# A change to a kernel

A Trainium2 kernel in Tile. Each change is traced through the code before it is run; then its result is given, and at the end why.

## The inputs

From the reference program:

~~~python
D_MODEL = 2048
BATCH = 1
SEQ = 256
DEPTH = 1
N_MIXERS = 2
N_META = 16
CONV_WIDTH = 31
HEAD_DIM = 64
N_HEADS = D_MODEL // HEAD_DIM
N_KV_HEADS = N_HEADS // 8
GROUP = N_HEADS // N_KV_HEADS
WINDOW = 128
BLOCK = 128
N_BUCKETS = 32
MAX_DISTANCE = 128
D_FF = ((8 * D_MODEL + 3 * 256 - 1) // (3 * 256)) * 256
QKV_WIDTH = (N_HEADS + 2 * N_KV_HEADS) * HEAD_DIM
RMS_EPS = 1e-6
LN_EPS = 1e-5
NEG_INF = -1e30
CHUNK = 64
CONV_WIDTH_2 = 1024
CONV_K = 3
SGU_WIDTH = 1024
SGU_HEADS = 8
SGU_HEAD_DIM = SGU_WIDTH // SGU_HEADS
SGU_BLOCK = 128
N_BRANCH = 2
IN_COLS = 3 * CONV_WIDTH_2 + 2 * SGU_WIDTH + N_BRANCH * D_MODEL
N_GROUPS = 4
EXPERTS_PER_GROUP = 4
N_EXPERTS = N_GROUPS * EXPERTS_PER_GROUP
TOP_K_INNER = 2
D_EXPERT = D_MODEL // 4
EPS = 1e-6
_drawn_inputs = setup_inputs
def setup_inputs(seed=0):
    out = dict(first_inputs(seed))
    for name, value in second_inputs(seed + 1).items():
        if name != "x":
            out[name + "_2"] = value
    return out
def setup_inputs(seed=0):
    import zlib
    import numpy as np
    out = dict(_drawn_inputs(seed))
    spreads = {}
    factors = {'norm_ffn_post': 3.191,
     'norm_mix_g_2': 3.529,
     'sgu_ln_g_2': 8.0,
     'sgu_ln_b_2': 29.941,
     'sgu_b_s_2': 6.987,
     'norm_ffn_g_2': 4.716,
     'b_router_group_2': 4.571,
     'b_router_expert_2': 64.0,
     'norm_final_g_2': 7.892}
    for name, (base, spread) in spreads.items():
        noise = np.random.default_rng([zlib.crc32(name.encode()), seed]).standard_normal(out[name].shape)
        drawn = base * np.exp(spread * noise) if base else spread * noise
        out[name] = jnp.asarray(drawn.astype(out[name].dtype))
    for name, factor in factors.items():
        out[name] = (out[name] * factor).astype(out[name].dtype)
    return out
~~~

## The kernel

This version passes the check below. Parts that the changes do not touch are left out, as marked.

~~~python
from collections import deque
from contextlib import ExitStack
import concourse.bass as bass
import concourse.tile as tile
from concourse import mybir
F32 = mybir.dt.float32
F32R = mybir.dt.float32r
BF16 = mybir.dt.bfloat16
I32 = mybir.dt.int32
ACT = mybir.ActivationFunctionType
OP = mybir.AluOpType
AX = mybir.AxisListType.X
P = 128
D = 2048
KB = D // P
T = 256
META = 16
N0 = T + META
TAPS = 31
LEFT = TAPS - 1 - META
SHIFT = 48
FB = 44
FH = 24
CB = 8
NE = 16
CAP = 64
OFF = 1000
VECS = [("b_in", 32), ("w_dw", TAPS * KB), ("b_dw", KB), ("ln_g", KB), ("ln_b", KB), ("b_out", KB),
        ("mix_pre", KB), ("mix_post", KB), ("ffn_pre", KB), ("ffn_post", KB), ("mix_2", KB),
        ("ffn_2", KB), ("final", KB), ("conv_w", 24)]
VOFF, NV = {}, 0
for _name, _n in VECS:
    VOFF[_name] = NV
    NV += _n
RAW_BUFS, HI_BUFS, LO_BUFS = 4, 5, 4
FILL_GU, FILL_DOWN, FILL_GATHER = 0.5, 0.5, 0.1
FILL_LAST = 0.3
LEAD, TURN, LATE, ON_PE = 3, 15, 4, 27
PE_TAPS = {k: 1 for k in range(7, 14)}
MOE_HI, MOE_LO = 4, 3
class Stream:
    def __init__(self, nc, raw, parts, order):
        self.nc, self.raw, self.parts, self.order = nc, raw, parts, order
        self.ahead, self.limit = (HI_BUFS, LO_BUFS), 2 * len(order)
        self.loaded = self.n_high = self.n_low = self.pos = 0
        self.raws, self.highs, self.lows = {}, {}, {}
    def load(self, upto):
        while self.loaded < min(upto, len(self.order)):
            t = self.raw.tile([P, 2048], F32, tag="raw", name=f"raw{self.loaded}")
            self.nc.sync.dma_start(out=t, in_=self.order[self.loaded][0])
            self.raws[self.loaded] = t
            self.loaded += 1
    def source(self, half):
        i, s = divmod(half, 2)
        self.load(i + 1)
        return self.raws[i][:, s * 1024 : (s + 1) * 1024]
    def high_to(self, halves):
        while self.n_high < halves:
            hi = self.parts.tile([P, 1024], F32R, tag="hi", bufs=HI_BUFS, name=f"hi{self.n_high}")
            self.nc.scalar.copy(hi, self.source(self.n_high))
            self.highs[self.n_high] = hi
            self.n_high += 1
    def low_to(self, halves):
        while self.n_low < halves:
            i, s = divmod(self.n_low, 2)
            eng = self.nc.gpsimd if self.order[i][1] else self.nc.vector
            lo = self.parts.tile([P, 1024], F32R, tag="lo", bufs=LO_BUFS, name=f"lo{self.n_low}")
            eng.tensor_tensor(lo, self.source(self.n_low), self.highs[self.n_low].bitcast(F32), OP.subtract)
            self.lows[self.n_low] = lo
            self.n_low += 1
            if s == 1:
                del self.raws[i]
                self.load(i + 1 + RAW_BUFS)
    def split_to(self, half, back=0):
        self.high_to(min(half + self.ahead[0] - back, self.limit))
        self.low_to(min(half + self.ahead[1] - back, self.limit))
    def take(self, half, back=0):
        self.split_to(half, back)
        return self.highs.pop(half), self.lows.pop(half)
    def half(self):
        self.pos += 1
        return self.take(self.pos - 1)
    def two_halves(self):
        self.pos += 2
        return [self.take(self.pos - 2 + n, n) for n in range(2)]
class Later:
    def __init__(self):
        self.waiting, self.begun = deque(), []
    def add(self, gen, mark=None):
        self.waiting.append((gen, mark))
    def step(self, begin=True):
        if self.waiting and begin:
            self.begun.append(self.waiting.popleft())
        self.begun = [x for x in self.begun if next(x[0], StopIteration) is not StopIteration]
    def drain(self):
        while self.waiting or self.begun:
            self.step()
    def clear(self, mark):
        while any(m == mark for _, m in (*self.waiting, *self.begun)):
            self.step()
def network(ctx, tc, a, out):
    nc = tc.nc
    ctx.enter_context(tc.manual_schedule())
    pool = lambda name, bufs=1, c=ctx, **kw: c.enter_context(tc.tile_pool(name=name, bufs=bufs, reuse_waits="tile", **kw))
    psum = pool("psum", space=bass.MemoryType.PSUM)
    bank = [psum.tile([P, 512], F32, name=f"bank{i}") for i in range(8)]
    const = pool("const")
    raw = pool("raw", RAW_BUFS)
    parts = pool("parts")
    tmp = pool("tmp", 2)
    tw = pool("tw", 5)
    later = Later()
    order = []
    for j in range(0, KB, 2):
        seq = [(j, 0), (j, 1), (j + 1, 0), (j + 1, 1)]
        order += [(a["cw_in"][jj, c], True) for jj, c in seq]
    order += [(a["cw_out"][g, c], g == 0 and c < 2) for g in range(2) for c in range(8)]
    for f0, f1 in ((0, FH), (FH, FB)):
        order += [(a["gu"][g, c], False) for g in range(f0 // 4, f1 // 4) for c in range(8)]
# ... lines 120 to 130 left out
    def mm(o, l, r, start, stop):
        nc.tensor.matmul(o, l, r, start=start, stop=stop, skip_group_check=True)
    def turn(o, x, n=P):
        nc.tensor.transpose(o, x, idt[:n, :n])
    def three(o, w, x, first, last):
        (wh, wl), (xh, xl) = w, x
        mm(o, wh, xh, first, False)
        mm(o, wh, xl, False, False)
        mm(o, wl, xh, False, last)
    x0 = const.tile([P, KB, N0], F32, name="x0")
    vec = const.tile([P, NV], F32, name="vec")
# ... lines 142 to 147 left out
    V = lambda name, i: vec[:, VOFF[name] + i : VOFF[name] + i + 1]
    ones = const.tile([P, P], F32, name="ones")
    nc.vector.memset(ones, 1.0 / D)
    eps6, eps5 = const.tile([P, 1], F32, name="eps6"), const.tile([P, 1], F32, name="eps5")
    nc.vector.memset(eps6, 1e-6)
    nc.vector.memset(eps5, 1e-5)
    const.tile([P, SHIFT - 8], F32, name="shift")
    aH = const.tile([P, KB, N0], F32R, name="aH")
    aL = const.tile([P, KB, N0], F32R, name="aL")
    y = const.tile([P, KB, T], F32, name="y")
    acc = const.tile([P, 2, T], F32, name="acc")
    rb = const.tile([P, T], F32, name="rb")
    xH, xL = ([t[:].rearrange("p a t -> p (a t)")[:, k * T : (k + 1) * T] for k in range(KB)] for t in (aH, aL))
    xs = list(zip(xH, xL))
    def two_parts(hi, lo, x):
        nc.scalar.copy(hi, x)
        nc.vector.tensor_tensor(lo, x, hi.bitcast(F32), OP.subtract)
    def rsqrt(r, v, eps):
        nc.scalar.activation(r, v, ACT.Sqrt, bias=eps)
        nc.vector.reciprocal(r, r)
    def to_all(r, o):
        for th in range(2):
            mm(o[:, th * P : (th + 1) * P], r[:, th : th + 1].to_broadcast([P, P]), idt, th == 0, True)
# ... lines 171 to 174 left out
    for k in range(0, KB, 2):
        sq, more = (tA.tile([P, N0], F32, tag=f"sq0{n}", bufs=3, name=f"sq0_{k + n}") for n in range(2))
# ... lines 177 to 183 left out
    r0 = wA.tile([P, N0], F32, name="r0")
# ... lines 185 to 187 left out
    ramp = const.tile([P, P], F32, name="ramp")
    nc.gpsimd.iota(ramp, pattern=[[1, P]], base=0, channel_multiplier=-1, allow_small_or_imprecise_dtypes=True)
    glu = [wA.tile([P, LEFT + N0], F32, name=f"glu{i}") for i in range(3)]
    for g in glu:
        nc.gpsimd.memset(g[:, :LEFT], 0.0)
    def normed(k):
        u = tA.tile([P, N0], F32, tag="u0", bufs=3, name=f"u0_{k}")
        nc.vector.scalar_tensor_tensor(u, x0[:, k, :], V("mix_pre", k), r0, OP.mult, OP.mult)
        yield
        nc.scalar.copy(aH[:, k, :], u)
        yield
        nc.vector.tensor_tensor(aL[:, k, :], u, aH[:, k, :].bitcast(F32), OP.subtract)
    dw = y
    accs = wA.tile([P, T], F32, name="accs")
    cen = wA.tile([P, T], F32, name="cen")
    idt = const.tile([P, P], F32, name="idt")
    const.tile([P, 88], F32, name="level")
    on_pe = range(TAPS - ON_PE, TAPS)
    diag = wA.tile([P, len(on_pe), P], F32, name="diag")
    neg = wA.tile([P, P], F32, name="neg")
    ahead = Later()
    for k in range(KB):
        ahead.add(normed(k))
    def conv_in(j, c):
        pa, pg = bank[2 * (j % 2)][:, :N0], bank[2 * (j % 2) + 1][:, :N0]
        for s in range(2):
            hi, lo = stream.half()
            for kk in range(4):
                k = c * 8 + s * 4 + kk
                if j == 0:
                    ahead.step()
                for n, o in enumerate((pa, pg)):
                    sl = slice((2 * kk + n) * P, (2 * kk + n + 1) * P)
                    three(o, (hi[:, sl], lo[:, sl]), (aH[:, k, :], aL[:, k, :]), k == 0, k == KB - 1)
    def gated(j):
        pa, pg = bank[2 * (j % 2)][:, :N0], bank[2 * (j % 2) + 1][:, :N0]
        sg = tA.tile([P, N0], F32, tag="sg", name=f"sg{j}")
        nc.scalar.activation(sg, pg, ACT.Sigmoid, bias=V("b_in", KB + j))
        nc.vector.scalar_tensor_tensor(glu[j % 3][:, LEFT:], pa, V("b_in", j), sg, OP.add, OP.mult)
    early = [wA.tile([P, T], F32, name=f"early{n}") for n in range(2)]
    def tap(j, t):
        end = TAPS - PE_TAPS.get(j, 0)
        ta, gl = bank[4 + j % 2][:, :T], glu[j % 3][:, t : t + T]
        nc.vector.scalar_tensor_tensor(dw[:, j, :] if t == end - 1 else ta, gl, V("w_dw", j * TAPS + t), early[j % 2] if t == 1 else ta, OP.mult, OP.add)
    def taps(j, upto):
        p, gl = early[j % 2], glu[j % 3]
        nc.scalar.activation(p, gl[:, :T], ACT.Identity, scale=V("w_dw", j * TAPS), bias=V("b_dw", j))
        one = deque((j, t) for t in range(1, upto))
        two = deque((j - 1, t) for t in range(TURN, TAPS - PE_TAPS.get(j - 1, 0)) if j)
        for _ in range(min(LEAD, len(two))):
            tap(*two.popleft())
        while one or two:
            for x in (one, two):
                if x:
                    tap(*x.popleft())
    def taps_on_pe(j):
        o = bank[6][:, T:]
        for i, t in enumerate(range(TAPS - PE_TAPS[j], TAPS)):
            mm(o, diags[j][:, i, :], glu[j % 3][:, t : t + T], i == 0, False)
        mm(o, neg, cen, False, True)
        moved[j] = tA.tile([P, T], F32, tag="moved", name=f"moved{j}")
        nc.scalar.copy(moved[j], o)
    def diag_of(j):
        diags[j] = tA.tile([P, max(PE_TAPS.values()), P], F32, tag="diag", name=f"diag{j}")
        for i, t in enumerate(range(TAPS - PE_TAPS[j], TAPS)):
            nc.scalar.activation(diags[j][:, i, :], idt, ACT.Copy, scale=V("w_dw", j * TAPS + t))
    diags, moved = {}, {}
    HEAD = 4
    pc = bank[6][:, :T]
    means, squares = bank[7][:, 4:8], bank[7][:, :4]
    def token_sums(o, t, first, last):
        for th in range(2):
            mm(o[:, 2 * th : 2 * th + 2], t[:, th * P : (th + 1) * P], ones[:, :2], first and th == 0, last)
    def summed(k, eng):
        if k == HEAD:
            eng.tensor_copy(accs, dw[:, k, :])
        else:
            eng.tensor_tensor(accs, accs, dw[:, k, :], OP.add)
        sq = tA.tile([P, T], F32, tag="sq", name=f"sq{k}")
        nc.scalar.activation(sq, dw[:, k, :], ACT.Square)
        return sq
    def conv_stats(k):
        if k < 0:
            return []
        if k < HEAD:
            if k:
                nc.gpsimd.tensor_tensor(cen, cen if k > 1 else dw[:, 0, :], dw[:, k, :], OP.add)
            return []
        if k == HEAD:
            mm(pc, ones, cen, True, True)
            nc.scalar.activation(cen, pc, ACT.Copy, scale=float(KB / HEAD))
        return centred(k)
    def centred(b):
        nc.gpsimd.tensor_tensor(dw[:, b, :], dw[:, b, :], moved.pop(b, cen), OP.add if b in PE_TAPS else OP.subtract)
        return [(b, summed(b, nc.gpsimd))]
    def add_squares(got):
        for b, sq in got:
            token_sums(squares, sq, b == HEAD, False)
    for _ in range(4):
        ahead.step()
    for j in range(2):
        for c in range(2):
            conv_in(j, c)
        gated(j)
        taps(j, TURN)
    nc.vector.tensor_scalar(idt, ramp, 0.0, None, OP.is_equal)
    nc.vector.tensor_scalar(neg, idt, -1.0, None, OP.mult)
    got, got_head = [], []
    for j in range(2, KB):
# ... lines 297 to 307 left out
        if j >= KB - 5:
            for i, t in enumerate(on_pe):
                if i % 4 == j - (KB - 5):
                    nc.scalar.activation(diag[:, i, :], idt, ACT.Copy, scale=V("w_dw", (KB - 1) * TAPS + t))
        if j < KB - 1:
            taps(j, TURN if j < KB - 2 else LATE)
# ... lines 314 to 318 left out
    while any(rests):
        for r in rests:
            if r:
                j, n, t = r.popleft()
                o, start = sums[j, n], (j, n, t) in ((jb, 1, LATE + 1), (jl, 0, 1))
                nc.vector.scalar_tensor_tensor(o if r or n else dw[:, j, :], glu[j % 3][:, t : t + T], V("w_dw", j * TAPS + t),
                                               (cen if n else early[j % 2]) if start else o, OP.mult, OP.subtract if n and start else OP.add)
    nc.vector.tensor_tensor(dw[:, jb, :], dw[:, jb, :], sums[jb, 1], OP.add)
    last = bank[0][:, :T]
    for i, t in enumerate(on_pe):
        mm(last, diag[:, i, :], glu[jl % 3][:, t : t + T], i == 0, False)
        if i == 8:
            add_squares(got)
            got = conv_stats(KB - 3)
    mm(last, neg, cen, False, True)
    add_squares(got)
    token_sums(means, accs, False, False)
    nc.vector.tensor_tensor(dw[:, jl, :], dw[:, jl, :], last, OP.add)
    for k in (jb, jl):
        sq = tA.tile([P, T], F32, tag="sq", name=f"sq{k}")
# ... lines 339 to 341 left out
    mn, d2, rs = (wA.tile([P, 2], F32, name=n) for n in ("mn", "d2", "rs"))
    mean, rstd = bank[2][:, :T], bank[3][:, :T]
    nc.vector.tensor_copy(mn, means[:, ::2])
    nc.vector.tensor_tensor(d2, mn, mn, OP.mult)
    nc.vector.tensor_tensor(d2, squares[:, ::2], d2, OP.subtract)
    nc.scalar.activation(rs, d2, ACT.Sqrt, bias=eps5)
    to_all(mn, mean)
    over = lambda k: nc.vector.tensor_tensor(dw[:, k, :], dw[:, k, :], mean, OP.subtract)
    over(0)
    nc.vector.reciprocal(rs, rs)
    to_all(rs, rstd)
    nc.scalar.preload_act_table(ACT.Silu)
    def ln_silu(k):
        u = tA.tile([P, T], F32, tag="u1", bufs=3, name=f"u1_{k}")
        if k:
            over(k)
        nc.vector.tensor_tensor(u, dw[:, k, :], rstd, OP.mult)
        yield
        nc.scalar.activation(u, u, ACT.Silu, bias=V("ln_b", k), scale=V("ln_g", k))
        nc.scalar.copy(xH[k], u)
        yield
        nc.vector.tensor_tensor(xL[k], u, xH[k].bitcast(F32), OP.subtract)
    side = [1]
    def region(s, i):
        return bank[4 * s + i // 2][:, (i % 2) * T : (i % 2 + 1) * T]
    AHEAD = 3
    def take_side():
        s = side[0]
        side[0] ^= 1
        later.clear(s)
        return s
    def next_half():
        for x in (later, ahead):
            x.step()
        got = stream.half()
        for x in (later, ahead):
            x.step(False)
        return got
    def eight(n_chunks, operand, evac, width=1, pre=None, at=None, eager=False, between=None):
        s = take_side()
        done = lambda u: later.add(evac(u, *[region(s, u * width + n) for n in range(width)]), s)
        if pre is not None:
            for k in range(2 * n_chunks):
                ahead.add(pre(k))
            for k in range(2 * AHEAD):
                ahead.step(k % 2 == 0)
        for c in range(n_chunks):
            if c == n_chunks - 3:
                later.drain()
            if pre is not None and c == n_chunks - 1:
                ahead.drain()
            if c < n_chunks - 1:
                for n in range(2):
                    hi, lo = next_half()
                    if c or pre is None:
                        for i in range(8):
                            sl = slice(i * P, (i + 1) * P)
                            three(region(s, i), (hi[:, sl], lo[:, sl]), operand(2 * c + n, i), c == 0 and n == 0 and i % 2 == 0, False)
                        continue
                    for x in range(2):
                        for i in range(8):
                            sl = slice(i * P, (i + 1) * P)
                            xh, xl = operand(n, i)
                            if x == 0:
                                mm(region(s, i), hi[:, sl], xh, n == 0 and i % 2 == 0, False)
                                mm(region(s, i), lo[:, sl], xh, False, False)
                            else:
                                mm(region(s, i), hi[:, sl], xl, False, False)
            else:
                w = stream.two_halves()
                for begin in (True, False) * 2:
                    later.step(begin)
                for i in range(8):
                    for n, (hi, lo) in enumerate(w):
                        sl = slice(i * P, (i + 1) * P)
                        three(region(s, i), (hi[:, sl], lo[:, sl]), operand(2 * c + n, i), False, n == 1)
                    if eager and i % 2:
                        for u in range((i - 1) // width, i // width + 1):
                            done(u)
                            later.step()
                        if between is not None:
                            between(i)
            if at is not None:
                at(c, s)
        if not eager:
            for u in range(8 // width):
                done(u)
    plain = lambda k, i: xs[k]
    def stage(f):
        f()
        return
        yield
    lone = [const.tile([P, T], F32, name=f"lone{n}") for n in range(2)]
    count = [0]
    def square_to(o):
        if o % 8 == 0:
            return acc[:, o // 8, :]
        if o >= KB - 2:
            return lone[o - KB + 2]
        count[0] += 1
        return tmp.tile([P, T], F32, tag="sq", name=f"sq_{count[0]}")
    def add_square(sq, o, gpsimd=False):
        if o % 8 and o < KB - 2:
            n = o // 8
            (nc.gpsimd if n or gpsimd else nc.vector).tensor_tensor(acc[:, n, :], acc[:, n, :], sq, OP.add)
    def h_squares(k):
        yield
        if k == 0:
            nc.scalar.activation(acc, h[:, k : k + 2, :], ACT.Square)
            return
        count[0] += 1
        sq = tmp.tile([P, 2, T], F32, tag="sq2", bufs=1, name=f"sqb_{count[0]}")
        nc.scalar.activation(sq, h[:, k : k + 2, :], ACT.Square)
        yield
        nc.vector.tensor_tensor(acc, acc, sq, OP.add)
    def total(ps, halves):
        for n in range(halves):
            mm(ps, ones, acc[:, n, :], n == 0, n == halves - 1)
    def residual(gain, r, nxt):
        def pre(k):
            t = tw.tile([P, T], F32, tag="t", name=f"res{gain}{k}")
            nc.vector.scalar_tensor_tensor(t, y[:, k, :], V(gain, k), r, OP.mult, OP.mult)
            nc.vector.tensor_tensor(h[:, k, :], h[:, k, :], t, OP.add)
            yield
            nc.scalar.activation(xH[k], h[:, k, :], ACT.Copy, scale=V(nxt, k))
            yield
            nc.vector.scalar_tensor_tensor(xL[k], h[:, k, :], V(nxt, k), xH[k].bitcast(F32), OP.mult, OP.subtract)
        return pre
    def natural_sums(o, halves, more=()):
        terms = [acc[:, n, :] for n in range(halves)] + list(more)
        for n, t in enumerate(terms):
            for th in range(2):
                mm(o[:, 2 * th : 2 * th + 2], t[:, th * P : (th + 1) * P], ones[:, :2], th == 0 and n == 0, n == len(terms) - 1)
    def evac_co(g):
        def f(u, ps):
            o = g * 8 + u
            nc.vector.tensor_scalar(y[:, o, :], ps, V("b_out", o), None, OP.add)
            yield
            sq = square_to(o)
            nc.scalar.activation(sq, y[:, o, :], ACT.Square)
            yield
            add_square(sq, o)
        return f
    for g in range(2):
        eight(8, plain, evac_co(g), pre=ln_silu if g == 0 else None, eager=g == 1)
        if g == 0:
            nc.scalar.preload_act_table(ACT.Sqrt)
    later.drain()
    rp, rn = (const.tile([P, 2], F32, name=n) for n in ("rp", "rn"))
    o = bank[4 * (side[0] ^ 1)]
    natural_sums(o[:, T:], 2, lone)
    rsqrt(rp, o[:, T : T + 4 : 2], eps6)
    to_all(rp, o[:, :T])
    to_ffn = residual("mix_post", o[:, :T], "ffn_pre")
    ctxA.close()
    ctxC = ctx.enter_context(ExitStack())
    wC = pool("wC", c=ctxC)
    wC.tile([P, SHIFT], F32, name="shiftC")
    hidH = wC.tile([P, FH, T], F32R, name="hidH")
    hidL = wC.tile([P, FH, T], F32R, name="hidL")
    rf = wC.tile([P, T], F32, name="rf")
    rfs = wC.tile([P, 2], F32, name="rfs")
    parked = [wC.tile([P, T], F32, name=f"parked{n}") for n in range(2)]
    def ffn_stat(s):
        yield
        for n in range(2):
            nc.scalar.copy(parked[n], region(s, n))
        yield
        o = bank[4 * s]
# ... lines 511 to 517 left out
        to_all(rn, o[:, :T])
        nc.scalar.copy(rf, o[:, :T])
    for part, (f0, f1) in enumerate(((0, FH), (FH, FB))):
        for g in range(f0 // 4, f1 // 4):
            def evac_gu(u, pg, pu, g=g, f0=f0):
                f = g * 4 - f0 + u
                if g == 0 and u == 0:
                    pg, pu = parked
                t = tw.tile([P, T], F32, tag="t", name=f"gt{g}_{u}")
# ... lines 527 to 531 left out
                yield
                nc.scalar.copy(hidH[:, f, :], t)
                yield
                nc.vector.tensor_tensor(hidL[:, f, :], t, hidH[:, f, :].bitcast(F32), OP.subtract)
            if g == 0:
                def mark_h(c, s):
                    if c == 7:
                        for k in range(0, KB, 2):
                            later.add(h_squares(k))
                        later.add(ffn_stat(s))
                        later.add(stage(lambda: None))
                eight(8, plain, evac_gu, 2, pre=to_ffn, at=mark_h)
            else:
                eight(8, plain, evac_gu, 2)
        for g in range(2):
            def evac_dn(u, ps, g=g, part=part):
                o = g * 8 + u
                if part == 0:
                    yield
                    nc.scalar.copy(y[:, o, :], ps)
                    return
                nc.vector.tensor_tensor(y[:, o, :], ps, y[:, o, :], OP.add)
                yield
                sq = square_to(o)
                nc.scalar.activation(sq, y[:, o, :], ACT.Square)
                yield
                add_square(sq, o)
            eight((f1 - f0) // 2, lambda k, i: (hidH[:, k, :], hidL[:, k, :]), evac_dn, eager=part == 1 and g == 1)
            if part == 1 and g == 0:
                nc.scalar.preload_act_table(ACT.Sqrt)
    later.drain()
    o = bank[4 * (side[0] ^ 1)]
    natural_sums(o[:, T:], 2, lone)
    nc.vector.tensor_tensor(rp, o[:, T : T + 4 : 2], rfs, OP.add)
    nc.scalar.activation(rp, rp, ACT.Sqrt)
    nc.vector.reciprocal(rp, rp)
    to_all(rp, o[:, :T])
    to_proj = residual("ffn_post", o[:, :T], "mix_2")
    ctxC.close()
    ctxD = ctx.enter_context(ExitStack())
    wD = pool("wD", c=ctxD)
    wD.tile([P, SHIFT], F32, name="shiftD")
    yH = wD.tile([P, 2 * CB, T], F32R, name="yH")
    yL = wD.tile([P, 2 * CB, T], F32R, name="yL")
    y2 = wD.tile([P, KB, T], F32, name="y2")
    flat = lambda t, i, n: t[:, i : i + n, :].rearrange("p a t -> p (a t)")
    lng, lnb, convz, zu = flat(y, 0, 4), flat(y, 4, 4), y[:, 8:16, :], y2[:, 0:8, :]
    vn = flat(y2, 8, 8).rearrange("p (h c) -> p h c", h=2)
    sig = lambda o: (y if o < KB else y2)[:, o % KB, :]
    r2 = wD.tile([P, T], F32, name="r2")
    r2s = wD.tile([P, T], F32, name="r2s")
    wsT = wD.tile([P, 8, P], F32, name="wsT")
    bsb = wD.tile([P, 8, P], F32, name="bsb")
    row = lambda ap, n: bass.AP(tensor=ap.tensor, offset=ap.offset, ap=[[0, P], [1, n]])
    nc.gpsimd.dma_start(out=bsb.rearrange("p h i -> p (h i)"), in_=row(a["sgu_bs"], 1024))
    nc.gpsimd.dma_start(out=wsT, in_=a["wsT"])
    nc.gpsimd.memset(wsT[64:, :, :64], 0.0)
    zp = [wD.tile([P, T + 2], F32, name=f"zp{i}") for i in range(2)]
    for z in zp:
        nc.gpsimd.memset(z[:, :2], 0.0)
    wr = const.tile([P, KB, 20], F32, name="wr")
    br = const.tile([P, 20], F32, name="br")
    nc.gpsimd.dma_start(out=wr, in_=a["wr"])
    nc.gpsimd.dma_start(out=br, in_=row(a["br"], 20))
    for k in range(KB):
        nc.gpsimd.tensor_tensor(wr[:, k, :], wr[:, k, :], V("ffn_2", k).to_broadcast([P, 20]), OP.mult)
    before, onesb = const.tile([P, P], BF16, name="before"), const.tile([P, P], BF16, name="onesb")
    fold = const.tile([P, P], F32, name="fold")
    slot_row, slot_col = const.tile([P, CAP], F32, name="slot_row"), const.tile([P, 1], F32, name="slot_col")
    falling = const.tile([P, 4], F32, name="falling")
    iota = lambda t, pattern, base, up: nc.gpsimd.iota(t, pattern=pattern, base=base, channel_multiplier=up, allow_small_or_imprecise_dtypes=True)
    nc.gpsimd.memset(onesb, 1.0)
    nc.gpsimd.memset(fold, 0.0)
    iota(slot_row, [[1, CAP]], -OFF, 0)
    iota(falling, [[-1, 4]], 4, 0)
    for half in (slice(0, 64), slice(64, P)):
        iota(slot_col[half, :], [[0, 1]], -OFF, 1)
    s = take_side()
    for k in range(KB):
        ahead.add(to_proj(k))
    for k in range(2 * AHEAD):
        ahead.step(k % 2 == 0)
    for c in range(8):
        for n in range(2):
            hi, lo = next_half()
            k = 2 * c + n
            for th in range(2):
                sl = slice(th * P, (th + 1) * P)
                for w, x in ((hi, xH), (hi, xL), (lo, xH)):
                    for q in range(2):
                        mm(bank[4 * s + 2 * th + q], x[k][:, sl], w[:, q * 512 : (q + 1) * 512], k == 0 and w is hi and x is xH, k == KB - 1 and w is lo)
    nc.gpsimd.dma_start(out=lng, in_=row(a["sgu_g"], 1024))
    nc.gpsimd.dma_start(out=lnb, in_=row(a["sgu_b"], 1024))
    def proj_stat():
        yield
        nc.scalar.copy(vn[:, 0, :512], bank[4 * s])
        yield
        o = bank[4 * s]
# ... lines 630 to 635 left out
        to_all(rn, o[:, :T])
        nc.scalar.copy(r2, o[:, :T])
        yield
        nc.gpsimd.tensor_tensor(r2s, r2, r2, OP.mult)
    st6, mv = wD.tile([P, 2, 2, 6], F32, name="st6"), wD.tile([P, 2, 2], F32, name="mv")
    sd = wD.tile([P, 2], F32, name="sd")
    def v_norm():
        for th in range(2):
            yield
            for q in range(2):
                to = vn[:, th, q * 512 : (q + 1) * 512]
                nc.scalar.activation(to, bank[4 * s + 2 * th + q] if th or q else to, ACT.Gelu_apprx_tanh, scale=rn[:, th : th + 1])
            yield
            for q in range(2):
                nc.vector.bn_stats(st6[:, th, q, :], vn[:, th, q * 512 : (q + 1) * 512])
            nc.vector.bn_aggr(mv[:, th, :], st6[:, th])
        yield
        nc.scalar.activation(sd, mv[:, :, 1], ACT.Sqrt, bias=eps6)
        nc.scalar.preload_act_table(ACT.Gelu_apprx_tanh)
        yield
        nc.vector.reciprocal(sd, sd)
        for th in range(2):
            nc.vector.tensor_scalar(vn[:, th, :], vn[:, th, :], mv[:, th, 0:1], sd[:, th : th + 1], OP.subtract, OP.mult)
            yield
            yield
        for t, op in ((lng, OP.mult), (lnb, OP.add)):
            for th in range(2):
                nc.vector.tensor_tensor(vn[:, th, :], vn[:, th, :], t, op)
                yield
                yield
    for k in range(0, KB, 2):
        later.add(h_squares(k))
    later.add(proj_stat())
    later.add(v_norm(), s)
    for g in range(2):
        def evac_ch(u, pc_, ph, g=g):
            j = g * 4 + u
            t = tw.tile([P, T], F32, tag="t", name=f"ct{j}")
            nc.vector.tensor_tensor(t, pc_, r2s, OP.mult)
            z, o = zp[j % 2], convz[:, j, :]
            nc.vector.tensor_tensor(z[:, 2:], ph, t, OP.mult)
            yield
            yield
            nc.vector.tensor_scalar(o, z[:, :T], V("conv_w", j * 3), None, OP.mult)
            for t in (1, 2):
                nc.vector.scalar_tensor_tensor(o, z[:, t : t + T], V("conv_w", j * 3 + t), o, OP.mult, OP.add)
        eight(8, plain, evac_ch, 2)
    def evac_b(i, ps):
        t = tw.tile([P, T], F32, tag="t", name=f"bt{i}")
        nc.vector.tensor_tensor(t, ps, convz[:, i, :], OP.mult)
        nc.vector.tensor_tensor(t, t, r2, OP.mult)
        yield
        nc.scalar.copy(yH[:, i, :], t)
        yield
        nc.vector.tensor_tensor(yL[:, i, :], t, yH[:, i, :].bitcast(F32), OP.subtract)
    eight(8, plain, evac_b)
    nc.vector.tensor_scalar(before, ramp, 0.0, None, OP.is_gt)
    for half in (slice(0, 64), slice(64, P)):
        nc.vector.tensor_copy(fold[half, :64], idt[half, half])
    def evac_u(i, ps):
        nc.vector.tensor_tensor(zu[:, i, :], ps, r2, OP.mult)
        yield
        nc.scalar.activation(zu[:, i, :], zu[:, i, :], ACT.Gelu_apprx_tanh)
    eight(8, plain, evac_u)
    def mixed(hd, o):
        t = tw.tile([P, T], F32, tag="t", name=f"vm{hd}")
        nc.vector.tensor_tensor(t.rearrange("p (n i) -> p n i", n=2), o.rearrange("p (n i) -> p n i", n=2),
                                bsb[:, hd, None, :].to_broadcast([P, 2, P]), OP.add)
        nc.vector.tensor_tensor(t, t, zu[:, hd, :], OP.mult)
        yield
        nc.scalar.copy(yH[:, CB + hd, :], t)
        yield
        nc.vector.tensor_tensor(yL[:, CB + hd, :], t, yH[:, CB + hd, :].bitcast(F32), OP.subtract)
    for g in range(4):
        def evac_g(i, ps, g=g):
            o = g * 8 + i
            nc.vector.tensor_tensor(sig(o), ps, r2, OP.mult)
            yield
            nc.scalar.activation(sig(o), sig(o), ACT.Sigmoid)
        def mixing(c, s):
            if c == 5:
                for hd in range(8):
                    o = region(s ^ 1, hd)
                    for n in range(2):
                        mm(o[:, n * P : (n + 1) * P], vn[:, n, hd * P : (hd + 1) * P], wsT[:, hd, :], hd % 2 == 0 and n == 0, True)
                    later.add(mixed(hd, o), s ^ 1)
        eight(8, plain, evac_g, at=mixing if g == 0 else None)
    for g in range(4):
        def evac_up(u, p1, p2, g=g):
            o = g * 4 + u
            t, t2 = (tw.tile([P, T], F32, tag="t", name=f"up{o}_{n}") for n in range(2))
            nc.vector.tensor_tensor(t, p1, sig(o), OP.mult)
            nc.vector.tensor_tensor(t2, p2, sig(KB + o), OP.mult)
            nc.vector.tensor_tensor(t, t, t2, OP.add)
            yield
            nc.scalar.copy(xH[o], t)
            yield
            nc.vector.tensor_tensor(xL[o], t, xH[o].bitcast(F32), OP.subtract)
        eight(4, lambda k, i: (yH[:, (i % 2) * CB + k, :], yL[:, (i % 2) * CB + k, :]), evac_up, 2)
    ctxE = ctx.enter_context(ExitStack())
    def evac_o(g):
        def f(u, ps):
            o = g * 8 + u
            nc.vector.tensor_tensor(h[:, o, :], h[:, o, :], ps, OP.add)
            yield
            sq = square_to(o)
            nc.scalar.activation(sq, h[:, o, :], ACT.Square)
            yield
            add_square(sq, o)
            yield
            nc.scalar.activation(y[:, o, :], h[:, o, :], ACT.Copy, scale=V("ffn_2", o))
        return f
    eight(8, plain, evac_o(0))
    nc.scalar.preload_act_table(ACT.Sqrt)
# ... lines 750 to 752 left out
    tH, tL = ([wE.tile([P, 2, 512], F32R, name=f"t{x}{q}") for q in range(4)] for x in "HL")
    small = lambda shape, name: wE.tile([P] + shape, F32, name=name)
    other = [bank[4 * (side[0] ^ 1) + i] for i in range(4)]
    lp = other[0][:20, :T]
    def router(k):
        mm(lp, wr[:, k, :], h[:, k, :], k == 0, k == KB - 1)
    def natural(q, banks):
        todo = []
        for th in range(2):
            o = banks[th]
            for n in range(4):
                turn(o[:, n * P : (n + 1) * P], y[:, 4 * q + n, th * P : (th + 1) * P])
            hi, lo = tH[q][:, th, :], tL[q][:, th, :]
            nc.scalar.copy(hi, o)
            todo.append(lambda hi=hi, lo=lo, o=o: nc.vector.tensor_tensor(lo, o, hi.bitcast(F32), OP.subtract))
        return todo
    def on_the_way(c, s):
        if c >= 4 and c < 7:
            for k in range((c - 4) * 3, min(8, (c - 3) * 3)):
                router(k)
        if c in (3, 4):
            for f in natural(c - 3, other[1:3] if c == 3 else [other[3], other[1]]):
                f()
    def router_behind(i):
        for k in (i + 5, i + 6):
            if 8 <= k:
                router(k)
    eight(8, plain, evac_o(1), at=on_the_way, eager=True, between=router_behind)
    later.drain()
    mine = [bank[4 * (side[0] ^ 1) + i] for i in range(4)]
    pr = mine[0]
    for k in range(14, KB):
        router(k)
    rn3 = small([2], "rn3")
    lt = wE.tile([20, T], F32, name="lt")
    natural_sums(pr, 2, lone)
    nc.scalar.copy(lt, lp)
    nc.scalar.activation(rn3, pr[:, 0:4:2], ACT.Sqrt, bias=eps6)
    nc.scalar.preload_act_table(ACT.Exp)
# ... lines 792 to 800 left out
    low2 = natural(2, [other[2], other[3]])
    low3 = natural(3, mine[2:4])
    rows = lambda t: t.rearrange("p a t e -> p (a t) e")
    bc = lambda t, n: t[:, :, None].to_broadcast([P, n, 4])
    lgr, lge = rows(lg), rows(lg[:, 1:])
    m1, top1, eq1, oh1 = small([10], "m1"), small([10], "top1"), small([10, 4], "eq1"), small([10, 4], "oh1")
    m2, top2, eq2, oh2 = small([8], "m2"), small([8], "top2"), small([8, 4], "eq2"), small([8, 4], "oh2")
    def first_of(x, m, eq, top, oh, n):
        nc.vector.tensor_reduce(m, x, AX, OP.max)
        nc.vector.tensor_tensor(eq, x, bc(m, n), OP.is_equal)
        nc.vector.tensor_tensor(eq, eq, falling[:, None, :].to_broadcast([P, n, 4]), OP.mult)
        nc.vector.tensor_reduce(top, eq, AX, OP.max)
        nc.vector.tensor_tensor(oh, eq, bc(top, n), OP.is_equal)
# ... lines 814 to 816 left out
    nc.vector.scalar_tensor_tensor(rest, oh1[:, 2:], -3.0e38, lge, OP.mult, OP.add)
    nc.vector.tensor_tensor(eg, lg[:, 0], bc(m1[:, :2], 2), OP.subtract)
    nc.scalar.activation(eg, eg, ACT.Exp)
    first_of(rest, m2, eq2, top2, oh2, 8)
    nc.vector.tensor_tensor(e2, m2, m1[:, 2:], OP.subtract)
    nc.scalar.activation(e2, e2, ACT.Exp)
    nc.scalar.preload_act_table(ACT.Silu)
    both = small([8, 4], "both")
    nc.vector.tensor_tensor(both, oh1[:, 2:], oh2, OP.add)
    chosen = lambda th: oh1[:, th, :]
    maskb = wE.tile([P, 2, NE], BF16, name="maskb")
    of_half = lambda t, th: t.rearrange("p (g t) e -> p g t e", t=2)[:, :, th, :]
    for th in range(2):
        nc.vector.tensor_tensor(maskb[:, th, :].rearrange("p (g e) -> p g e", e=4), of_half(both, th), bc(chosen(th), 4), OP.mult)
    pp = pr[:, 384:416]
    mm(pp[:, :NE], before, maskb[:, 0, :], True, True)
    mm(pp[:, NE:], onesb, maskb[:, 0, :], False, False)
    mm(pp[:, NE:], before, maskb[:, 1, :], False, True)
    place = small([2, 2 * NE], "place")
    nc.vector.scalar_tensor_tensor(place[:, :, :NE], maskb, -float(OFF), pp.rearrange("p (t e) -> p t e", t=2), OP.mult, OP.add)
    turn_of = ["first"]
    def one_hot(q):
        t = wF.tile([P, 2, 4, CAP], F32R, tag="hot", name=f"hot{q}_{turn_of[0]}")
        for th in range(2):
            nc.vector.tensor_tensor(t[:, th], place[:, th, 4 * q : 4 * q + 4, None].to_broadcast([P, 4, CAP]),
                                    slot_row[:, None, :].to_broadcast([P, 4, CAP]), OP.is_equal)
        return t
    def X(k):
        return (aH if k < 8 else aL)[:].rearrange("p a t -> p (a t)")[:, (k % 8) * 512 : (k % 8 + 1) * 512]
    def gather(k, hot, o):
        for n, t in enumerate((tH, tL)):
            for th in range(2):
                mm(o[:, n * T : (n + 1) * T], t[k // 4][:, th, k % 4 * P : (k % 4 + 1) * P], hot[:, th].rearrange("p e s -> p (e s)"), n == 0 and th == 0, th == 1)
    def gathered(k, o, eng):
        eng(X(k).rearrange("p (e n s) -> p n e s", n=2, s=CAP), o.rearrange("p (n e s) -> p n e s", n=2, s=CAP))
    hot = one_hot(0)
    placeT = wE.tile([2 * NE, T], F32, name="placeT")
    most, more = small([1], "most"), small([3], "more")
    nmore, nmore_i = small([1], "nmore"), wE.tile([P, 1], I32, name="nmore_i")
    by_half = lambda t: t.rearrange("p (g t) -> p g t", t=2)
    def gates():
        for f in low2 + low3:
            f()
            yield
        to_all(rn3, bank[3][:, :T])
        nc.scalar.copy(rb, bank[3][:, :T])
        yield
        nc.vector.tensor_reduce(pg, eg, AX, OP.add)
        nc.vector.tensor_scalar(w1, e2, 1.0, None, OP.add)
        nc.vector.reciprocal(pg, pg)
        nc.vector.reciprocal(w1, w1)
        yield
        nc.vector.tensor_tensor(by_half(w1), by_half(w1), pg[:, None, :].to_broadcast([P, 4, 2]), OP.mult)
        nc.vector.tensor_tensor(by_half(w1), by_half(w1), oh1[:, :2].rearrange("p t g -> p g t"), OP.mult)
        nc.vector.tensor_tensor(e2, e2, w1, OP.mult)
# ... lines 872 to 882 left out
        pn = bank[3][:, T : T + NE]
        mm(pn, onesb, maskb[:, 0, :], True, False)
        mm(pn, onesb, maskb[:, 1, :], False, True)
        yield
        nc.vector.tensor_reduce(most, pn, AX, OP.max)
# ... lines 888 to 891 left out
    yx = wE.tile([P, 8, T], F32, name="yx")
    Yt = [t.rearrange("p a t -> p (a t)") for t in (y[:, :8, :], y[:, 8:, :], yx)]
    def experts(hot, stream, extra):
# ... lines 895 to 897 left out
        def product(o, x, hi, lo, g, first, last):
            sl = slice(g * 512, (g + 1) * 512)
            mm(o, x, hi[:, sl], first, False)
            mm(o, x, lo[:, sl], False, last)
        def beat():
            got = stream.half()
            for _ in range(len(posts)):
                posts.popleft()()
            if jobs:
                jobs.popleft()()
            return got
        def fill(us):
            credit[0] = min(credit[0] + us, 1.0)
            while todo and credit[0] > 0:
                cost, f = todo.popleft()
                credit[0] -= cost
                f()
        def post(f, b=None):
            done = []
            def once():
                if not done:
                    done.append(1)
                    f()
            posts.append(once)
            if b is not None:
                reads[b] = once
        def spare():
            b = ring[0]
            ring.rotate(-1)
            if b in reads:
                reads.pop(b)()
            return b, bank[b]
        def spread(e):
            b, o = spare()
            for n in range(2):
                mm(o[:, n * T : (n + 1) * T], idt[: 2 * NE, n * NE + e : n * NE + e + 1].to_broadcast([2 * NE, P]), placeT, n == 0, True)
            sc = wF.tile([P, T], F32, tag="sc", bufs=5, name=f"sc{e}_{turn_of[0]}")
            rs = wF.tile([P, 1], F32, tag="rs", name=f"rs{e}_{turn_of[0]}")
            def scale():
                nc.vector.scalar_tensor_tensor(sc, o[:, :T], slot_col, rb, OP.is_equal, OP.mult, accum_out=rs)
                nc.vector.tensor_tensor(sc, o[:, T:], sc, OP.mult)
            post(scale, b)
            scat[e], rsl[e] = sc, rs
        def scatter(k, es):
# ... lines 942 to 945 left out
            def add():
                nc.vector.tensor_tensor(h[:, k, :], h[:, k, :], o[:, :T], OP.add)
                if NE - 1 in es:
                    post(square)
            def square():
                sq = square_to(k)
                nc.scalar.activation(sq, h[:, k, :], ACT.Square)
                post(lambda: add_square(sq, k, True))
            post(add, b)
        def between(e):
            gu = wF.tile([P, 2, 512], F32, tag="gu", bufs=1, name=f"gu{e}_{turn_of[0]}")
            def out_of_bank():
                nc.scalar.activation(gu[:, 0, :], bank[0], ACT.Copy, scale=rsl[e])
                nc.scalar.copy(gu[:, 1, :], bank[1])
            def folded(g):
                for f in range(4):
                    mm(bank[4 + g][:, f * P : (f + 1) * P], gu[:, g, f * P : (f + 1) * P], fold, f == 0, True)
            view = lambda g: bank[4 + g].rearrange("p (f s) -> p f s", f=4)[:, :, :CAP]
            sg = wF.tile([P, 4, CAP], F32, tag="sg", bufs=1, name=f"sg{e}_{turn_of[0]}")
            hd = wF.tile([P, 4, P], F32R, tag="hd", name=f"hd{e}_{turn_of[0]}")
            hids[e] = hd
            def silu():
                nc.scalar.activation(sg, view(0), ACT.Silu)
            def high():
                nc.scalar.copy(hd[:, :, :CAP], sg)
                if e == NE - 1:
                    nc.scalar.preload_act_table(ACT.Sqrt)
# ... lines 973 to 989 left out
                        def out_of_bank(c=c, o=o):
                            nc.scalar.copy(Yt[e % 3][:, c * 512 : (c + 1) * 512], o)
                            es = (e,) if e in (0, NE - 1) else (e - 1, e)
                            if e == NE - 1 or e % 2 == 0:
                                for k in range(4 * c, 4 * c + 4):
                                    todo.append((0.43 * len(es), lambda k=k: scatter(k, es)))
# ... lines 996 to 1063 left out
def kernel(**inputs):
# ... lines 1065 to 1106 left out
    aps = {n: nc.dram_tensor(n, v.shape, F32, kind="ExternalInput").ap() for n, v in arr.items()}
    out = nc.dram_tensor("out", (P, KB, T), F32, kind="ExternalOutput").ap()
# ... lines 1109 to 1114 left out
~~~

## The check

Each version is built for the chip and then run in the instruction-level simulator with its race detector on. The run must end, and the outputs must be finite and agree with the reference within bounds. A version can fail by a data race, a semaphore race, a deadlock, NaN or inf, wrong values, a read of memory that it has not written, or a refusal by the build. The simulator fills memory that was never written with NaN and refuses most reads of bytes that still belong to an earlier tile. Tile gives a tile its slot at its first write; tiles of one tag take their slots in the order in which the code first writes them, while other ready work may be reordered; a deadlock over slots is found when the kernel is built.

## Change 1, to the kernel above

~~~diff
--- before.py
+++ after.py
@@ -19,6 +19,7 @@
 TAPS = 31
 LEFT = TAPS - 1 - META
 SHIFT = 48
+LONE = 3
 FB = 44
 FH = 24
 CB = 8
@@ -370,8 +371,9 @@
         side[0] ^= 1
         later.clear(s)
         return s
+    slow = Later()
     def next_half():
-        for x in (later, ahead):
+        for x in (later, ahead, slow):
             x.step()
         got = stream.half()
         for x in (later, ahead):
@@ -431,17 +433,17 @@
         f()
         return
         yield
-    lone = [const.tile([P, T], F32, name=f"lone{n}") for n in range(2)]
+    lone = [const.tile([P, T], F32, name=f"lone{n}") for n in range(LONE)]
     count = [0]
     def square_to(o):
         if o % 8 == 0:
             return acc[:, o // 8, :]
-        if o >= KB - 2:
-            return lone[o - KB + 2]
+        if o >= KB - LONE:
+            return lone[o - KB + LONE]
         count[0] += 1
         return tmp.tile([P, T], F32, tag="sq", name=f"sq_{count[0]}")
     def add_square(sq, o, gpsimd=False):
-        if o % 8 and o < KB - 2:
+        if o % 8 and o < KB - LONE:
             n = o // 8
             (nc.gpsimd if n or gpsimd else nc.vector).tensor_tensor(acc[:, n, :], acc[:, n, :], sq, OP.add)
     def h_squares(k):
@@ -472,6 +474,9 @@
         for n, t in enumerate(terms):
             for th in range(2):
                 mm(o[:, 2 * th : 2 * th + 2], t[:, th * P : (th + 1) * P], ones[:, :2], th == 0 and n == 0, n == len(terms) - 1)
+    def idle_products(o, n):
+        for _ in range(n):
+            mm(o, idt, idt, True, True)
     def evac_co(g):
         def f(u, ps):
             o = g * 8 + u
@@ -488,10 +493,13 @@
             nc.scalar.preload_act_table(ACT.Sqrt)
     later.drain()
     rp, rn = (const.tile([P, 2], F32, name=n) for n in ("rp", "rn"))
-    o = bank[4 * (side[0] ^ 1)]
+    o, unread = (bank[4 * (side[0] ^ 1) + n] for n in range(2))
+    idle_products(unread[:, :P], 2)
     natural_sums(o[:, T:], 2, lone)
     rsqrt(rp, o[:, T : T + 4 : 2], eps6)
+    idle_products(unread[:, :P], 2)
     to_all(rp, o[:, :T])
+    idle_products(unread[:, :P], 6)
     to_ffn = residual("mix_post", o[:, :T], "ffn_pre")
     ctxA.close()
     ctxC = ctx.enter_context(ExitStack())
@@ -560,12 +568,15 @@
             if part == 1 and g == 0:
                 nc.scalar.preload_act_table(ACT.Sqrt)
     later.drain()
-    o = bank[4 * (side[0] ^ 1)]
+    o, unread = (bank[4 * (side[0] ^ 1) + n] for n in range(2))
+    idle_products(unread[:, :P], 2)
     natural_sums(o[:, T:], 2, lone)
+    idle_products(unread[:, :P], 3)
     nc.vector.tensor_tensor(rp, o[:, T : T + 4 : 2], rfs, OP.add)
     nc.scalar.activation(rp, rp, ACT.Sqrt)
     nc.vector.reciprocal(rp, rp)
     to_all(rp, o[:, :T])
+    idle_products(unread[:, :P], 6)
     to_proj = residual("ffn_post", o[:, :T], "mix_2")
     ctxC.close()
     ctxD = ctx.enter_context(ExitStack())
@@ -649,7 +660,8 @@
             for q in range(2):
                 nc.vector.bn_stats(st6[:, th, q, :], vn[:, th, q * 512 : (q + 1) * 512])
             nc.vector.bn_aggr(mv[:, th, :], st6[:, th])
-        yield
+        slow.add(v_scaled())
+    def v_scaled():
         nc.scalar.activation(sd, mv[:, :, 1], ACT.Sqrt, bias=eps6)
         nc.scalar.preload_act_table(ACT.Gelu_apprx_tanh)
         yield
@@ -657,11 +669,9 @@
         for th in range(2):
             nc.vector.tensor_scalar(vn[:, th, :], vn[:, th, :], mv[:, th, 0:1], sd[:, th : th + 1], OP.subtract, OP.mult)
             yield
-            yield
         for t, op in ((lng, OP.mult), (lnb, OP.add)):
             for th in range(2):
                 nc.vector.tensor_tensor(vn[:, th, :], vn[:, th, :], t, op)
-                yield
                 yield
     for k in range(0, KB, 2):
         later.add(h_squares(k))
@@ -698,14 +708,15 @@
         nc.scalar.activation(zu[:, i, :], zu[:, i, :], ACT.Gelu_apprx_tanh)
     eight(8, plain, evac_u)
     def mixed(hd, o):
-        t = tw.tile([P, T], F32, tag="t", name=f"vm{hd}")
-        nc.vector.tensor_tensor(t.rearrange("p (n i) -> p n i", n=2), o.rearrange("p (n i) -> p n i", n=2),
-                                bsb[:, hd, None, :].to_broadcast([P, 2, P]), OP.add)
-        nc.vector.tensor_tensor(t, t, zu[:, hd, :], OP.mult)
-        yield
-        nc.scalar.copy(yH[:, CB + hd, :], t)
-        yield
-        nc.vector.tensor_tensor(yL[:, CB + hd, :], t, yH[:, CB + hd, :].bitcast(F32), OP.subtract)
+        t = tmp.tile([P, 2, T], F32, tag="sq2", bufs=1, name=f"vm{hd}")
+        both = slice(CB + hd, CB + hd + 2)
+        nc.vector.tensor_tensor(t.rearrange("p h (n i) -> p h n i", n=2), o.rearrange("p (h n i) -> p h n i", h=2, n=2),
+                                bsb[:, hd : hd + 2, None, :].to_broadcast([P, 2, 2, P]), OP.add)
+        nc.vector.tensor_tensor(t, t, zu[:, hd : hd + 2, :], OP.mult)
+        yield
+        nc.scalar.copy(yH[:, both, :], t)
+        yield
+        nc.vector.tensor_tensor(yL[:, both, :], t, yH[:, both, :].bitcast(F32), OP.subtract)
     for g in range(4):
         def evac_g(i, ps, g=g):
             o = g * 8 + i
@@ -713,12 +724,12 @@
             yield
             nc.scalar.activation(sig(o), sig(o), ACT.Sigmoid)
         def mixing(c, s):
-            if c == 5:
-                for hd in range(8):
+            if 2 <= c <= 5:
+                for hd in (2 * c - 4, 2 * c - 3):
                     o = region(s ^ 1, hd)
                     for n in range(2):
                         mm(o[:, n * P : (n + 1) * P], vn[:, n, hd * P : (hd + 1) * P], wsT[:, hd, :], hd % 2 == 0 and n == 0, True)
-                    later.add(mixed(hd, o), s ^ 1)
+                later.add(mixed(hd - 1, bank[4 * (s ^ 1) + c - 2]), s ^ 1)
         eight(8, plain, evac_g, at=mixing if g == 0 else None)
     for g in range(4):
         def evac_up(u, p1, p2, g=g):
@@ -829,6 +840,7 @@
     for th in range(2):
         nc.vector.tensor_tensor(maskb[:, th, :].rearrange("p (g e) -> p g e", e=4), of_half(both, th), bc(chosen(th), 4), OP.mult)
     pp = pr[:, 384:416]
+    idle_products(mine[1][:, :P], 7)
     mm(pp[:, :NE], before, maskb[:, 0, :], True, True)
     mm(pp[:, NE:], onesb, maskb[:, 0, :], False, False)
     mm(pp[:, NE:], before, maskb[:, 1, :], False, True)
@@ -850,6 +862,7 @@
     def gathered(k, o, eng):
         eng(X(k).rearrange("p (e n s) -> p n e s", n=2, s=CAP), o.rearrange("p (n e s) -> p n e s", n=2, s=CAP))
     hot = one_hot(0)
+    idle_products(mine[1][:, :P], 4)
     placeT = wE.tile([2 * NE, T], F32, name="placeT")
     most, more = small([1], "most"), small([3], "more")
     nmore, nmore_i = small([1], "nmore"), wE.tile([P, 1], I32, name="nmore_i")
~~~

### Trace

1. The hunks in order.
- `LONE = 3`: new constant.
- `slow = Later()`, stepped once per `next_half`.
- `lone` grows to three [128, 256] fp32 tiles in `const`; `square_to` and `add_square` move the threshold from 14 to 13.
- `idle_products`: matmuls `idt` × `idt`, start and stop set, into 128 columns of a bank.
- After `evac_co`, and after `evac_dn`: idle products into `bank[4*(side[0]^1)+1][:, :P]`.
- `v_norm` hands its second part to `slow` as `v_scaled`, with fewer yields.
- `mixed` handles two heads, tile [128, 2, 256] with tag `sq2`, `bufs=1`, in `tmp`.
- `mixing` runs at c = 2..5, one bank of side `s ^ 1` each.
- Idle products into `mine[1][:, :P]`, before `pp` and after `one_hot(0)`.

2. `LONE`. `square_to` gives `acc` for o = 0 and 8, `lone[0..2]` for o = 13, 14, 15, a `sq` tile otherwise. `add_square` adds for o = 1..7 and 9..12. `natural_sums(..., 2, lone)` takes `list(more)`, so five terms cover all sixteen blocks once. All three printed callers follow evacuations with o = 8..15, which write each `lone` first. The consumer of the squares from `scatter` lies in left-out lines 996 to 1063, which the diff does not touch; it is not printed. Growth is 1 KiB per partition; the total cannot be formed.

3. Idle products after `evac_co` and `evac_dn`. `take_side` flips `side[0]`, so `side[0]^1` is the side just used, s. `unread` is `bank[4s+1]`, holding regions 2 and 3. Are those read before being overwritten? `later.drain()` precedes, so every evacuation read is already emitted and the idle write follows it as a write after read on the tile `bank`, which Tile orders. The start flag clears bits only in bank 4s+1; `natural_sums` and `to_all` use bank 4s. The next use of bank 4s+1 begins with `i % 2 == 0` start (or `k == 0` start in the projection). Operands: fp32 [128,128] in SBUF, output 128 fp32 columns in one bank, legal for TensorE. `idt` is written by `tensor_scalar(idt, ramp, ...)` long before.

4. Idle products into `mine[1]`. The live banks there are `pr = mine[0]`, `mine[2:4]` (read late by `low3`), `other[2]`, `other[3]`. Region data of `mine[1]` was drained at `later.drain()`. Lines 792 to 800 are left out; what they write, `lg` among it, is not printed. In printed lines nothing reads `mine[1]` across either group. `pp` sits in `mine[0]`, so its group keeps its bits.

5. When `v_scaled` runs. `later` holds four `evac` leftovers at most: none here besides 8 `h_squares`, `proj_stat`, `v_norm` marked s. The first `evac_ch` call takes side s^1 and reaches `later.drain()` at c = 5 after 10 begins. By that drain `v_norm` has ended: all its bank reads and `bn_aggr` are emitted, then `slow.add(v_scaled())`. The bank guard `clear(s)` still covers every PSUM read, since `v_scaled` touches SBUF only.

6. Does `slow` finish without a drain? `v_scaled` has 1 + 2 + 4 = 7 yields, so 8 steps. Each `eight(8, ...)` calls `next_half` 14 times. The first call leaves at least 4 (c = 5, 6), the second gives 14. It ends by the fourth half of the second `evac_ch` call, three calls before `mixing` reads `vn`. `lng` and `lnb` are `y[0:8]`, next overwritten by `sig(0..7)` in `evac_g` g = 0, far later. `mv` is complete before the `Sqrt`. Order inside the generator is unchanged.

7. Is side `s ^ 1` free at c = 2? It holds the `evac_u` results, added as eight generators after that non-eager call. The queue is then empty otherwise (drained at c = 5 of the `evac_u` call). In the g = 0 call: `take_side` clears mark s, finding none. Each `next_half` does `step()` (begin one) and `step(False)`. For generator i the first step emits the multiply from `ps`, the second the Gelu. Halves by the end of chunk c: 2(c+1) begins.
- c = 2: 6 begun, u = 0..5 complete. `mixing` writes hd 0, 1, bank 0 of the side; reads `zu[0:2]` later. Done.
- c = 3: u = 6, 7 begin and complete; `mixed(0)` still waits. `mixing` writes hd 2, 3, bank 1.
- c = 4: hd 4, 5, bank 2, evacuated at c = 2.
- c = 5: hd 6, 7, bank 3, evacuated at c = 3.
Every bank is read before it is rewritten.

8. Bank and index match. `region(s^1, hd)` is `bank[4(s^1) + hd//2]`; hd = 2c-4, 2c-3 gives hd//2 = c-2, equal to the bank passed. After the loop hd = 2c-3, so `hd - 1` is 0, 2, 4, 6. Start is set once per bank (even hd, n = 0); the other three matmuls write disjoint columns with cleared bits and overwrite, the idiom that the Trainium skill, PSUM — Partial Sum Buffer, gives. The view `(h n i)` of 512 columns matches `(hd % 2) * T + n * P`. `both` covers 8..9 up to 14..15 of 16.

9. One slot for `sq2`. A second tile written before the first one's last read is emitted would close a cycle on the VectorE queue. Each `mixed` takes three steps: write, copy, subtract.
- c = 4, first half: `step()` begins `vm0` (write), `step(False)` copies.
- Second half: `step()` appends `vm2`, then walks `begun` in order: `vm0` emits the subtract, its last read, then `vm2` allocates and writes. `step(False)`: `vm2` copies.
- `at(4)` adds `vm4`. c = 5 starts with `later.drain()`: first step finishes `vm2`, then begins `vm4`; two more finish it.
- `at(5)` adds `vm6`; c = 6 begins it alone and finishes it in the second half.
The drain is where two could begin in consecutive steps, but only `vm4` waits there. The shape equals the earlier `sq2` tiles of `h_squares`, all finished, so no growth. `tile` is called at the first step, as generators start lazily.

10. Operands of `mixed`. The add takes one PSUM input, and an SBUF broadcast [128, 2, 2, 128] with steps 128, 0, 1: three free dims, partitions from dim 0. Output is SBUF fp32. `bsb` and `wsT` are written by DMA at the head of the phase; the Trainium skill, DVE scalar operands page, names a tensor-tensor layout with three 3-D patterns. The copy and subtract write F32R slices of `yH`, `yL`, contiguous 512 elements. Side `s ^ 1` is reused at g = 1 after `later.clear`, and `vm6` has ended. Outside `mixed`, `yH[8:16]` is read first in the `eight(4, ...)` call with `evac_up`.

11. Weighing. No printed line yields a fault. The riskiest new access is the single `sq2` slot, closed by the in-order walk in `self.begun = [x for x in self.begun ...]`, which emits each subtract before the next write. Residual risks: left-out lines handling `lone` with a fixed count or using `mine[1]`, and 1 KiB more SBUF. The forecast is that the version passes.

Verdict before the run: it passes the check (chance of passing: 77 in 100).

### Result

The version passed the check. It also gave the right result on a Trainium2 chip.

## Why change 1 passed

A near version deadlocked:

~~~text
DeadlockException: Deadlock detected!
Tile raw230_14858 (needed by I-14859, InstDMACopy from kernel.py::51) is waiting for a slot of tag 'raw' of pool 'raw' (bufs=4); all of that tag's slots are held by raw226_14579, raw227_14645, raw228_14711, raw229_14779.
Tile vm6_14848 (needed by I-14849, InstTensorTensor from kernel.py::713) is waiting for a slot of tag 'sq2' of pool 'tmp' (bufs=1); all of that tag's slots are held by vm4_14844.
If the tiles on a line above must be live at the same time, raise bufs= for their tag or give some of them another tag.
  line 1122, in kernel: with tile.TileContext(nc) as tc, ExitStack() as ctx:
~~~

From that version to this one:

~~~diff
--- before.py
+++ after.py
@@ -725,10 +725,10 @@
             nc.scalar.activation(sig(o), sig(o), ACT.Sigmoid)
         def mixing(c, s):
-            if 1 <= c <= 4:
-                for hd in (2 * c - 2, 2 * c - 1):
+            if 2 <= c <= 5:
+                for hd in (2 * c - 4, 2 * c - 3):
                     o = region(s ^ 1, hd)
                     for n in range(2):
                         mm(o[:, n * P : (n + 1) * P], vn[:, n, hd * P : (hd + 1) * P], wsT[:, hd, :], hd % 2 == 0 and n == 0, True)
-                later.add(mixed(hd - 1, bank[4 * (s ^ 1) + c - 1]), s ^ 1)
+                later.add(mixed(hd - 1, bank[4 * (s ^ 1) + c - 2]), s ^ 1)
         eight(8, plain, evac_g, at=mixing if g == 0 else None)
     for g in range(4):
~~~

The tightest place is `mixed`, whose tile has tag `sq2` with `bufs=1`. Its first instruction, on VectorE, needs the slot; the slot frees only after the previous tile's subtract into `yL`, also on VectorE. The rule comes from the code and the message: that subtract must be emitted before the next tile's first write. A `mixed` takes three steps. `next_half` steps `later` twice per begin, and `self.begun` is walked in order, so the subtract precedes the next write. `later.drain()` begins one generator on every step, so two waiting `mixed` there overlap.

With `2 <= c <= 5`, the drain at c = 5 finds `vm2` begun and only `vm4` waiting; `vm6` is added after it and runs alone at c = 6.

The near version had `1 <= c <= 4`. The eight `evac_u` generators still take the begins of c = 0..3, so `vm0` and `vm2` begin at c = 4, and `vm4` and `vm6` both wait at the drain. Step one finishes `vm2` and writes `vm4`; step two copies `vm4` and writes `vm6`, ahead of the subtract of `vm4`. The message says so: `vm6_14848` waits for `sq2`, held by `vm4_14844`. The `raw230_14858` line likely follows from the blocked VectorE queue. The build found it, so no program reached a chip.

The trace in hindsight. Step 9 decided it: it walked the single `sq2` slot and saw that only `vm4` waits at the drain. Step 5 is false in "holds four `evac` leftovers at most": a non-eager `eight` of width 1 leaves eight, as step 7 counts; the slip changes nothing. Step 3 is false in "or `k == 0` start in the projection": the projection takes the other side, and in the printed lines bank 4s+1 is next written by the first `evac_ch` call, whose `i % 2 == 0` start covers it. Steps 2 and 4 rested on left-out lines (996 to 1063, 792 to 800), and step 10 took the legality of the four-dimensional operands from a layout mention. The pass settles those doubts: the handling of `lone`, the use of `mine[1]`, the extra 1 KiB and the operand shapes.

To carry over. When deferred generators under `tc.manual_schedule()` allocate from a tag with one slot, step the queue by hand through every drain point and check that each tile's last read is emitted before the next tile's first write on the same engine; shifting the trigger by one chunk can leave two waiting at the drain.
